# Prefetch of the second phase's first weights and hidden-half tile at the end of the first phase, with PE warm-up matmuls around the phase boundary

A Trainium2 kernel in raw Bass, reviewed for correctness before it was run.

## The reference

~~~python
import jax, jax.numpy as jnp
from jax import lax
import numpy as np
D_MODEL = 1024
BATCH = 1
SEQ = 2048
DEPTH = 1
ATT_HEADS = 8
ATT_KV_HEADS = 2
HEAD_DIM = 64
ATT_WIDTH = ATT_HEADS * HEAD_DIM
KV_WIDTH = ATT_KV_HEADS * HEAD_DIM
IDX_HEADS = 8
IDX_DIM = 64
TOPK_MAX = 256
Q_BLOCK = 128
ROPE_THETA = 500000.0
ROPE_FRACTION = 4
HG_HEADS = 4
HG_KDIM = 128
HG_VDIM = 128
HG_FWIDTH = HG_HEADS * HG_KDIM
HG_WIDTH = HG_HEADS * HG_VDIM
CHUNK = 64
MIX_WIDTH = ATT_WIDTH + HG_WIDTH
D_FF = ((-(-8 * D_MODEL // 3) + 255) // 256) * 256
NORM_EPS = 1e-6
IN_SPLITS = (ATT_WIDTH, KV_WIDTH, KV_WIDTH, IDX_HEADS * IDX_DIM, IDX_DIM, IDX_HEADS,
             HG_FWIDTH, HG_FWIDTH, HG_WIDTH, HG_WIDTH)
IN_WIDTH = sum(IN_SPLITS)
kernel_name = "hymba_dsa_hgrn2_sandwich_layer"
def rms_norm(x, gain):
    x32 = x.astype(jnp.float32)
    y = x32 * lax.rsqrt(jnp.mean(x32 * x32, axis=-1, keepdims=True) + NORM_EPS)
    return (y * gain.astype(jnp.float32)).astype(x.dtype)
def partial_rope(x, pos):
    d = x.shape[-1]
    rd = d // ROPE_FRACTION
    half = rd // 2
    inv = ROPE_THETA ** (-jnp.arange(half, dtype=jnp.float32) / half)
    ang = pos.astype(jnp.float32)[:, None] * inv[None, :]
    ang = ang.reshape((ang.shape[0],) + (1,) * (x.ndim - 3) + (half,))
    cos = jnp.cos(ang).astype(x.dtype)
    sin = jnp.sin(ang).astype(x.dtype)
    x1 = x[..., :half]
    x2 = x[..., half:rd]
    return jnp.concatenate([x1 * cos - x2 * sin, x2 * cos + x1 * sin, x[..., rd:]], axis=-1)
def split_columns(p):
    pts = []
    acc = 0
    for s in IN_SPLITS[:-1]:
        acc += s
        pts.append(acc)
    return jnp.split(p, pts, axis=-1)
def dsa_attention(q, k, v, qi, ki, wi):
    B, T = q.shape[0], q.shape[1]
    S = k.shape[1]
    topk = min(TOPK_MAX, S // 4)
    nb = T // Q_BLOCK
    key_pos = jnp.arange(S)
    group = ATT_HEADS // ATT_KV_HEADS
    def to_blocks(a):
        return jnp.swapaxes(a.reshape((B, nb, Q_BLOCK) + a.shape[2:]), 0, 1)
    qpos = jnp.arange(T).reshape(nb, Q_BLOCK)
    def block(args):
        qb, qib, wib, tpos = args
        rel = jax.nn.relu(jnp.einsum('bthd,bsd->btsh', qib, ki))
        iscore = jnp.einsum('btsh,bth->bts', rel, wib).astype(jnp.float32)
        causal = key_pos[None, :] <= tpos[:, None]
        iscore = jnp.where(causal[None], iscore, -jnp.inf)
        _, idx = lax.top_k(iscore, topk)
        valid = idx <= tpos[None, :, None]
        ksel = jax.vmap(lambda kk, ii: kk[ii])(k, idx)
        vsel = jax.vmap(lambda vv, ii: vv[ii])(v, idx)
        qg = qb.reshape(B, Q_BLOCK, ATT_KV_HEADS, group, HEAD_DIM)
        s = jnp.einsum('btgrd,btkgd->btgrk', qg, ksel).astype(jnp.float32) * (HEAD_DIM ** -0.5)
        s = jnp.where(valid[:, :, None, None, :], s, -jnp.inf)
        p = jax.nn.softmax(s, axis=-1).astype(v.dtype)
        o = jnp.einsum('btgrk,btkgd->btgrd', p, vsel)
        return o.reshape(B, Q_BLOCK, ATT_WIDTH)
    out = lax.map(block, (to_blocks(q), to_blocks(qi), to_blocks(wi), qpos))
    return jnp.swapaxes(out, 0, 1).reshape(B, T, ATT_WIDTH)
def hgrn2_chunkwise(q, k, v, logf):
    B, T, H, K = q.shape
    V = v.shape[-1]
    nc = T // CHUNK
    def chunks(a):
        return jnp.moveaxis(a.reshape(B, nc, CHUNK, H, a.shape[-1]), 1, 0)
    tri = jnp.tril(jnp.ones((CHUNK, CHUNK), dtype=bool))
    def step(state, inp):
        qc, kc, vc, gc = inp
        b = jnp.cumsum(gc, axis=1)
        o_inter = jnp.einsum('bthk,bhkv->bthv', qc * jnp.exp(b), state)
        diff = b[:, :, None] - b[:, None, :]
        decay = jnp.exp(jnp.where(tri[None, :, :, None, None], diff, -jnp.inf))
        a = jnp.einsum('bthk,bshk,btshk->bhts', qc, kc, decay)
        o_intra = jnp.einsum('bhts,bshv->bthv', a, vc)
        b_last = b[:, -1]
        new_state = jnp.exp(b_last)[..., None] * state + jnp.einsum(
            'bshk,bshv->bhkv', kc * jnp.exp(b_last[:, None] - b), vc)
        return new_state, o_inter + o_intra
    s0 = jnp.zeros((B, H, K, V), jnp.float32)
    _, o = lax.scan(step, s0, (chunks(q), chunks(k), chunks(v), chunks(logf)))
    return jnp.moveaxis(o, 0, 1).reshape(B, T, H, V)
def hgrn2_mixer(hq, hf, hi, hg, lb_param, out_gain, layer):
    B, T = hq.shape[0], hq.shape[1]
    lb = jnp.cumsum(jax.nn.softmax(lb_param.astype(jnp.float32), axis=0), axis=0)[layer]
    f = lb + (1.0 - lb) * jax.nn.sigmoid(hf.astype(jnp.float32))
    logf = jnp.log(f).reshape(B, T, HG_HEADS, HG_KDIM)
    k = (1.0 - f).reshape(B, T, HG_HEADS, HG_KDIM)
    q = jax.nn.silu(hq.astype(jnp.float32)).reshape(B, T, HG_HEADS, HG_KDIM)
    v = hi.astype(jnp.float32).reshape(B, T, HG_HEADS, HG_VDIM)
    o = hgrn2_chunkwise(q, k, v, logf)
    o = rms_norm(o, out_gain.reshape(HG_HEADS, HG_VDIM))
    o = o.reshape(B, T, HG_WIDTH) * jax.nn.silu(hg.astype(jnp.float32))
    return o.astype(hq.dtype)
def setup_inputs(seed: int = 0) -> dict:
    key = jax.random.key(seed)
    ks = jax.random.split(key, 13)
    f32 = jnp.float32
    def w(k, shape, fan_in):
        return jax.random.normal(k, shape, f32) * (fan_in ** -0.5)
    def gain(k, shape):
        return 1.0 + 0.02 * jax.random.normal(k, shape, f32)
    return {
        "x": jax.random.normal(ks[0], (BATCH, SEQ, D_MODEL), f32),
        "norm_pre_mix": gain(ks[1], (DEPTH, D_MODEL)),
        "w_in": w(ks[2], (DEPTH, D_MODEL, IN_WIDTH), D_MODEL),
        "w_out": w(ks[3], (DEPTH, MIX_WIDTH, D_MODEL), MIX_WIDTH),
        "norm_post_mix": gain(ks[4], (DEPTH, D_MODEL)),
        "hg_lower_bound": jax.random.normal(ks[5], (DEPTH + 1, HG_FWIDTH), f32),
        "hg_out_norm": gain(ks[6], (DEPTH, HG_WIDTH)),
        "norm_pre_ffn": gain(ks[7], (DEPTH, D_MODEL)),
        "w_gate": w(ks[8], (DEPTH, D_MODEL, D_FF), D_MODEL),
        "w_up": w(ks[9], (DEPTH, D_MODEL, D_FF), D_MODEL),
        "w_down": w(ks[10], (DEPTH, D_FF, D_MODEL), D_FF),
        "norm_post_ffn": gain(ks[11], (DEPTH, D_MODEL)),
    }
def reference(x, norm_pre_mix, w_in, w_out, norm_post_mix, hg_lower_bound, hg_out_norm,
              norm_pre_ffn, w_gate, w_up, w_down, norm_post_ffn):
    B, T, _ = x.shape
    pos = jnp.arange(T)
    idx_scale = (IDX_HEADS ** -0.5) * (IDX_DIM ** -0.5)
    for l in range(DEPTH):
        h = rms_norm(x, norm_pre_mix[l])
        proj = jnp.einsum('btd,de->bte', h, w_in[l])
        q, k, v, qi, ki, wi, hq, hf, hi, hg = split_columns(proj)
        q = partial_rope(q.reshape(B, T, ATT_HEADS, HEAD_DIM), pos)
        k = partial_rope(k.reshape(B, T, ATT_KV_HEADS, HEAD_DIM), pos)
        v = v.reshape(B, T, ATT_KV_HEADS, HEAD_DIM)
        qi = partial_rope(qi.reshape(B, T, IDX_HEADS, IDX_DIM), pos)
        ki = partial_rope(ki, pos)
        wi = wi * idx_scale
        att_out = dsa_attention(q, k, v, qi, ki, wi)
        hg_out = hgrn2_mixer(hq, hf, hi, hg, hg_lower_bound, hg_out_norm[l], l)
        mix = jnp.einsum('bte,ed->btd', jnp.concatenate([att_out, hg_out], axis=-1), w_out[l])
        x = x + rms_norm(mix, norm_post_mix[l])
        h2 = rms_norm(x, norm_pre_ffn[l])
        ff = jax.nn.silu(jnp.einsum('btd,df->btf', h2, w_gate[l])) * jnp.einsum('btd,df->btf', h2, w_up[l])
        ff = jnp.einsum('btf,fd->btd', ff, w_down[l])
        x = x + rms_norm(ff, norm_post_ffn[l])
    return x
_drawn_inputs = setup_inputs
def setup_inputs(seed=0):
    import zlib
    import numpy as np
    out = dict(_drawn_inputs(seed))
    spreads = {}
    factors = {'norm_post_mix': 3.496,
     'hg_out_norm': 3.459,
     'norm_pre_ffn': 3.443,
     'norm_post_ffn': 4.894}
    for name, (base, spread) in spreads.items():
        noise = np.random.default_rng([zlib.crc32(name.encode()), seed]).standard_normal(out[name].shape)
        drawn = base * np.exp(spread * noise) if base else spread * noise
        out[name] = __import__('jax').numpy.asarray(drawn.astype(out[name].dtype))
    for name, factor in factors.items():
        out[name] = (out[name] * factor).astype(out[name].dtype)
    return out
~~~

## The kernel before

This version passed the check below.

Parts that the change does not touch are left out, as marked.

~~~python
from contextlib import ExitStack
import numpy as np
import concourse.bass as bass
from concourse import mybir
F32 = mybir.dt.float32
F32R = mybir.dt.float32r
BF16 = mybir.dt.bfloat16
ALU = mybir.AluOpType
ACT = mybir.ActivationFunctionType
AX_X = mybir.AxisListType.X
P = 128
T, D = 2048, 1024
NB = T // P
KD = D // P
HEADS, KV, HD = 8, 2, 64
GROUP = HEADS // KV
ATT = HEADS * HD
IH = 8
TOPK = 256
HG, HK = 4, 128
FF = 2816
NF = FF // P
EPS = 1e-6
ROPE = 8
THETA = 500000.0
SPLITS = (512, 128, 128, 512, 64, 8, 512, 512, 512, 512)
Q0, K0, V0, QI0, KI0, WI0, HQ0, HF0, HI0, HG0 = [sum(SPLITS[:n]) for n in range(10)]
IN_W = sum(SPLITS)
CHUNKS = [(HQ0 + 342 * n, 342) for n in range(5)] + [(HQ0 + 1710, 338)] + [(338 * n, 338) for n in range(4)]
NC_IN = len(CHUNKS)
NH_IN = 6
CW = 342
W_AT = [KD * sum(w for _, w in CHUNKS[:n]) for n in range(NC_IN)]
IDX_SCALE = (IH ** -0.5) * (HD ** -0.5)
SM_SCALE = HD ** -0.5
NEG = -1.0e30
TAKEN = -3.0e38
LEVELS = (64, 32, 16, 8, 4, 2, 1)
NM = len(LEVELS) + 1
NL = len(LEVELS)
SB = 512
NS = T // SB
TS = SB // P
def shape_constants():
    t = np.arange(P)
    ident = np.eye(P, dtype=np.float32)
    sums = np.zeros((P, NM + 1, P), np.float32)
    pick = np.zeros((P, NL, P), np.float32)
# ... lines 49 to 60 left out
    rope = np.ascontiguousarray(rope.reshape(NB, P, 2, half).transpose(1, 0, 2, 3))
    return dict(c_ident=ident, c_sums=sums, c_pick=pick, c_causal=causal, c_rope=rope)
class Carried:
    def __init__(self, nc, ctx):
        def sb(name, shape):
            return ctx.enter_context(nc.sbuf_tensor(name, shape, F32))
        self.ident = sb("ident", [P, P])
        self.causal = sb("causal", [P, P])
        self.rope = sb("rope", [P, T // P, 2, ROPE])
        self.xt = sb("xt", [P, 3, D])
        flat = self.xt.rearrange("p n d -> p (n d)")
        self.row = flat[:, 0:2 * HQ0].rearrange("p (n d) -> p n d", n=2)
        self.rt = flat[:, 2 * HQ0:2 * HQ0 + 4 * (KV + HEADS) * ROPE].rearrange("p (n h d) -> p n h d", n=4, d=ROPE)
        self.const_in = ctx.enter_context(nc.semaphore("c_const_in"))
        self.row_in = [ctx.enter_context(nc.semaphore(f"c_row_in{n}")) for n in range(2)]
def turned_rows(g, eng, link, kept, rt, b):
    eng.wait_ge(kept.row_in[b % 2], 16 * (b // 2 + 1))
    r = kept.row[:, b % 2, :]
    for c0, n_heads in ((Q0, HEADS + KV), (QI0, IH + 1)):
        x = r[:, c0:c0 + n_heads * HD].rearrange("p (h d) -> p h d", d=HD)
        x1, x2 = x[:, :, 0:ROPE], x[:, :, ROPE:2 * ROPE]
        cos = kept.rope[:, b, 0:1, :].broadcast_to([P, n_heads, ROPE])
        sin = kept.rope[:, b, 1:2, :].broadcast_to([P, n_heads, ROPE])
        for n, (xx, cs) in enumerate(((x1, cos), (x2, sin), (x2, cos), (x1, sin))):
            last = g.tensor_tensor(rt[:, n, 0:n_heads, :], xx, cs, ALU.mult)
        link(last)
        g.tensor_tensor(x1, rt[:, 0, 0:n_heads, :], rt[:, 1, 0:n_heads, :], ALU.subtract)
        link(g.tensor_tensor(x2, rt[:, 2, 0:n_heads, :], rt[:, 3, 0:n_heads, :], ALU.add))
def project_hgrn_phase(nc, a, proj_d, mix_d, kept):
    HG_COLS, AT_COLS = list(range(NH_IN)), list(range(NH_IN, NC_IN))
    PASSES = [(0, HG_COLS), (0, AT_COLS), (1, HG_COLS), (2, HG_COLS), (2, AT_COLS), (3, HG_COLS),
              (3, AT_COLS), (1, AT_COLS)]
    chunks = [(s, col) for s, cols in PASSES for col in cols]
    NPROD = 4 * len(chunks)
# ... lines 95 to 98 left out
    SLOTS = 9
# ... lines 100 to 102 left out
    for i in range(4):
        uses_tile[i] = i
    for c in range(1, len(chunks)):
        if chunks[c][0] != chunks[c - 1][0]:
            for i, (load, norm) in enumerate(((-20, -11), (-18, -9), (-16, -7), (-4, -2))):
                e = len(tiles)
                tiles.append(4 * chunks[c][0] + i)
                turned_after[4 * c - 4 + i] = e
# ... lines 111 to 113 left out
    NT = len(tiles)
    with ExitStack() as ctx:
        def sb(name, shape, dt=F32):
            return ctx.enter_context(nc.sbuf_tensor(name, shape, dt))
        def psum(name, shape):
            return ctx.enter_context(nc.psum_tensor(name, shape, F32))
        def sem(name):
            return ctx.enter_context(nc.semaphore("p_" + name))
# ... lines 122 to 126 left out
        stage = sb("stage", [P, 2, 2, CW])
        xt = kept.xt
        gain = sb("gain_in", [P, D])
        ident = kept.ident
        ss = sb("ss_p", [P, 4])
        var = sb("var_p", [P, 4])
# ... lines 133 to 166 left out
        SA = psum("SA_p", [P, 2, 1024])
        PJ = psum("PJ", [P, 3, 512])
        SD = psum("SD", [P, 512])
# ... lines 170 to 207 left out
        def pair(key):
            return SA[:, use[key] % 2, :]
        def wait_pair_read(eng, n):
            done = reader[:n + 1].count(reader[n])
            eng.wait_ge(sa_free_act if reader[n] == "act" else sa_free_dve, done)
        def wait_pair_free(eng, key):
            if use[key] >= 2:
# ... lines 215 to 232 left out
        H_ROW = dict(q=0, f=512, i=1024, g=1536)
        block = ctx.enter_context(nc.Block())
        @block.sync
        def _(sp):
# ... lines 237 to 240 left out
            def load_w(c, u):
                if c >= 1:
                    sp.wait_ge(w_lo_ready, 2 * (c - 1) + u + 1)
                at, half = W_AT[chunks[c][1]], KD // 2 * width(c)
                sp.dma_start(w_raw[:, half_of(c, u)], a["w_in"][:, at + u * half:at + (u + 1) * half]).then_inc(w_in[u], 16)
            def store(n):
                sp.wait_ge(staged, n + 2)
                c0, w = CHUNKS[chunks[chunk_of(n)][1]]
                t = 4 * chunks[chunk_of(n)][0] + n % 4
                rows = proj_d[t * P:(t + 2) * P, c0:c0 + w].rearrange("(i p) e -> p i e", p=P)
                sp.dma_start(rows, stage[:, n // 2 % 2, :, 0:w]).then_inc(stored[n // 2 % 2], 16)
            def load_row(b):
                if b >= 2:
                    sp.wait_ge(ho_done, HG * (b - 1))
                    sp.wait_ge(gg_ready, b - 1)
                sp.wait_ge(stored[b % 4 // 2], 16 * rows_at[b // 4])
                sp.dma_start(row[:, b % 2, :], proj_d[b * P:(b + 1) * P, HQ0:IN_W]).then_inc(row_in[b % 2], 16)
            row_before = [max(4 * rows_at[b // 4], begin[b - 1] + begin[b - 1] % 2 if b >= 2 else 0) for b in range(NB)]
            load_x(0)
            sp.dma_start(gain[:], a["norm_pre_mix"].broadcast_to([P, D])).then_inc(first_in, 16)
            sp.dma_start(ident[:], a["c_ident"]).then_inc(first_in, 16)
            load_w(0, 0)
            load_w(0, 1)
            load_x(1)
            load_x(2)
            sp.dma_start(am[:].rearrange("p a m t -> p (a m t)")[:, 0:(NM + 1) * P], a["c_sums"].rearrange("p m t -> p (m t)"))\
              .then_inc(const_in, 16)
            sp.dma_start(pick[:], a["c_pick"]).then_inc(const_in, 16)
            for n in range(2):
                sp.dma_start(lb[:, n, :], a["hg_lower_bound"][n:n + 1, :].broadcast_to([P, 512])).then_inc(const_in, 16)
            sp.dma_start(g_hg[:], a["hg_out_norm"].broadcast_to([P, 512])).then_inc(const_in, 16)
            load_x(3)
            load_w(1, 0)
            load_w(1, 1)
            for n in range(0, NPROD, 2):
                for e in loaded_at.get(n, []):
                    load_x(e)
                for b in range(NB):
                    if row_before[b] == n:
                        load_row(b)
                if chunk_of(n) + 2 < NPROD // 4:
                    load_w(chunk_of(n) + 2, n % 4 // 2)
                if n == 148:
                    wait_pair_full(sp, ("xT", NT - 1))
                    sp.dma_start(kept.causal[:], a["c_causal"]).then_inc(kept.const_in, 16)
                    sp.dma_start(kept.rope[:], a["c_rope"]).then_inc(kept.const_in, 16)
                    for b in range(2):
                        sp.dma_start(kept.row[:, b, 0:HQ0], proj_d[b * P:(b + 1) * P, 0:HQ0]).then_inc(kept.row_in[b], 16)
                store(n)
            for half in stored:
                sp.wait_ge(half, 16 * NPROD // 4)
            sp.wait_ge(mix_stored, 16 * NB)
        @block.gpsimd
        def _(pool):
            g = nc.gpsimd
            link = linker(pool, pool_step)
            link(g.memset(mhalf[:], -0.5))
            def root(t):
                s = slice(t % 4, t % 4 + 1)
                pool.wait_ge(ss_ready, t + 1)
                link(g.tensor_scalar(var[:, s], ss[:, s], 1.0 / D, EPS, ALU.mult, ALU.add))
                g.tensor_tensor(rstd[:, s], var[:, s], mhalf[:, 0:1], ALU.pow).then_inc(rstd_ready, 1)
            def dense(first, end):
                for n in range(first, end):
                    if n in normed_at:
                        root(normed_at[n])
            def norm(b):
                pool.wait_ge(hss_ready, b + 1)
                if b >= 1:
                    pool.wait_ge(hg_half, b)
                link(g.tensor_scalar(hvar[:], hss[:], 1.0 / HK, EPS, ALU.mult, ALU.add))
                g.tensor_tensor(hrstd[:], hvar[:], mhalf[:], ALU.pow).then_inc(hrstd_ready, 1)
# ... lines 313 to 320 left out
            norm(NB - 1)
            dense(begin[NB], NPROD)
        @block.scalar
        def _(act):
# ... lines 325 to 336 left out
            def next_hi(c, u):
                act.wait_ge(w_in[u], 16 * (c + 1))
                e = half_of(c, u)
                s.activation(w_hi[:, c % 2, e], w_raw[:, e], ACT.Copy).then_inc(w_hi_ready, 1)
            def highs_behind(n):
                if n % 4 < 2 and chunk_of(n) + 1 < NPROD // 4:
                    next_hi(chunk_of(n) + 1, n % 4)
            def evacuate(n):
# ... lines 345 to 385 left out
            def squares(b):
                act.wait_ge(ho_done, HG * (b + 1))
                if b >= 1:
                    act.wait_ge(hg_half, b)
                s.activation(osb[:], heads(SD[:]), ACT.Copy).then_inc(ho_out, 1)
                act.wait_ge(ho_out, b + 1)
# ... lines 392 to 394 left out
            def store_mix(b):
                act.wait_ge(hg_half, b + 1)
                act.dma_start(mix_d[b * P:(b + 1) * P, ATT:D], mix[:]).then_inc(mix_stored, 16)
            square(0)
            square(1)
# ... lines 400 to 441 left out
        def _(dve):
# ... lines 443 to 487 left out
            def output_gate(b):
                z = row[:, b % 2, H_ROW["g"]:H_ROW["g"] + 512]
                if b >= 1:
                    dve.wait_ge(hg_half, b)
                link(v.scalar_tensor_tensor(gg[:], sig[:, 2, :], 1.0, z, ALU.add, ALU.mult))
                v.tensor_tensor(gg[:], gg[:], g_hg[:], ALU.mult).then_inc(gg_ready, 1)
# ... lines 494 to 528 left out
            def hgrn_half(b):
                dve.wait_ge(hrstd_ready, b + 1)
                dve.wait_ge(gg_ready, b + 1)
                if b >= 1:
                    dve.wait_ge(mix_stored, 16 * b)
                for h in range(HG):
                    last = v.scalar_tensor_tensor(mix[:, h * HK:(h + 1) * HK], osb[:, h, :], hrstd[:, h:h + 1],
                                                  gg[:, h * HK:(h + 1) * HK], ALU.mult, ALU.mult)
                last.then_inc(hg_half, 1)
            link(v.memset(state[:], 0.0))
            dve.wait_ge(first_in, 32)
# ... lines 540 to 565 left out
            for b in range(NB):
# ... lines 567 to 592 left out
                dense(slot_end(b, 7), slot_end(b, 8))
            dve.wait_ge(kept.const_in, 2 * 16)
            scratch = decay[:].rearrange("p a m t -> p (a m t)")[:, 0:4 * (KV + HEADS) * ROPE]
            turned_rows(v, dve, link, kept, scratch.rearrange("p (n h d) -> p n h d", n=4, d=ROPE), 0)
# ... lines 597 to 599 left out
        def _(pe):
# ... lines 601 to 651 left out
            def levels(b, h):
# ... lines 653 to 656 left out
                for m in range(NL):
                    last = t.matmul(out[:, m, :], ke[:, h % 2, m, :], qe[:, h % 2, m, :], start=True, stop=True)
                last.then_inc(sa_full, 1)
            def carried(b, h):
# ... lines 661 to 669 left out
            def key_values(b):
# ... lines 671 to 673 left out
                for h in range(HG):
                    last = t.matmul(pair(key)[:, h * HK:(h + 1) * HK], khat[:, h * HK:(h + 1) * HK], v[:, h, :],
                                    start=True, stop=True)
                last.then_inc(sa_full, 1)
            pe.wait_ge(first_in, 32)
# ... lines 679 to 697 left out
                dense(slot_end(b, 4), slot_end(b, 5))
                decays(b, 3)
                output(b, 0)
                dense(slot_end(b, 5), slot_end(b, 6))
                levels(b, 2)
                carried(b, 2)
                output(b, 1)
                dense(slot_end(b, 6), slot_end(b, 7))
                levels(b, 3)
                carried(b, 3)
                key_values(b)
                output(b, 2)
                dense(slot_end(b, 7), slot_end(b, 8))
            output(NB - 1, 3)
            dense(begin[NB], NPROD)
EARLY = tuple(range(1, NS)) + (0,)
LAST = NS - 1
GROUPS = [(f, min(f + 4, NF)) for f in range(0, NF, 4)]
NG = len(GROUPS)
HID = 5
NU = 2 * 4 + 4 * NF + 2 * NF
RING = 8
SPLIT_KEPT = (1, 2, 3)
def mixer_phase(nc, a, proj_d, mix_d, x1_d, split_d, out, kept):
    NK = lambda b: (b + 1) * P
    NCH = lambda b: -(-NK(b) // 512)
    pairs_of = lambda b: -(-NK(b) // 1024)
    FIRST_TWO = min(b for b in range(NB) if pairs_of(b) == 2)
    asked, answered = (1, 4, 7), (2, 5, 8)
    SEARCH = {(0, "A"): (0,), (0, "B"): (1,), (1, "A"): (2,), (2, "A"): (3,), (2, "B"): (4,), (3, "A"): (5,), (4, "A"): (6,),
              (4, "B"): (7,), (5, "A"): (8,), (6, "A"): (9,), (6, "B"): (10,), (7, "A"): (11,)}
    LATE_SEARCH = {(3, "B"): (0, 1), (4, "A"): (2,), (4, "B"): (3, 4), (5, "A"): (5,), (5, "B"): (6, 7),
# ... lines 730 to 734 left out
    COUNTS = len(asked)
    items = []
    for s in EARLY:
        items += [("half", s, i) for i in range(TS)]
        items += [("part", s, 1, n, i) for n in range(2) for i in range(TS)]
    OUTS = [(n, i) for pair_of in range(0, TS, 2) for n in range(2) for i in (pair_of, pair_of + 1)]
    for s in range(NS):
        outs = [("out", s, 0, n, i) for n, i in OUTS]
        if s == 0:
            items += [("turn", 0, 0), ("turn", 0, 1)] + outs[:4]
            FIRST = len(items)
# ... lines 746 to 753 left out
        for g, (f0, f1) in enumerate(GROUPS):
# ... lines 755 to 759 left out
            for n in range(2):
                for i in range(TS):
                    items.append(("down", s, g, n, i))
    at = {x: n for n, x in enumerate(items)}
    def ends_up(x, m):
        return x[0] == "up" and x[3] == m and x[4:] in ((1,), (1, 1))
# ... lines 766 to 768 left out
    for x in items:
        if x[0] in ("half", "turn", "gap"):
            h_order[x] = len(h_order)
        if x[0] != "gap":
            done_count[x] = len(done_count) + 1
# ... lines 774 to 860 left out
    BESIDE = {"half": 0.5, "turn": 0.5, "gap": 0.5}
    PARTS_FROM = slots.index(("A", 0, 0))
    fills, done = {}, 0
    for s in range(-1, NS - 1):
# ... lines 865 to 875 left out
        for k in window:
# ... lines 877 to 881 left out
            fills[k] = (first, done)
        assert done == last + 1
    with ExitStack() as ctx:
        def sb(name, shape, dt=F32):
            return ctx.enter_context(nc.sbuf_tensor(name, shape, dt))
        def sb_two(name, shape, raw_name, raw_shape):
            at = -(-nc.sbuf_base // 32) * 32
            rounded = sb(name, shape, F32R)
            return rounded, nc.alloc_sbuf_tensor_at(raw_name, raw_shape, F32, offset=at)
        def psum(name, shape):
            return ctx.enter_context(nc.psum_tensor(name, shape, F32))
        def sem(name):
            return ctx.enter_context(nc.semaphore("m_" + name))
        ident, causal, row = kept.ident, kept.causal, kept.row
        wis = sb("wis", [P, 2, IH])
        KT, acc_last = sb_two("KT", [P, 3, T], "acc_last", [P, 6, D])
        V = sb("V", [P, NB, KV * HD])
# ... lines 899 to 915 left out
        top8 = sb("top8", [P, 8])
        want8 = sb("want8", [P, 8])
        use8 = sb("use8", [P, 8], mybir.dt.uint8)
        prob = sb("prob", [P, 2, T])
        mnp = sb("mnp", [P, HEADS, 2])
        nmx = sb("nmx", [P, HEADS])
        den = sb("den", [P, HEADS])
        rden = sb("rden", [P, HEADS])
        pT = sb("pT", [P, 2, 512])
        rel = prob[:, 0, :].rearrange("p (n k) -> p n k", n=2)
        h_at = -(-nc.sbuf_base // 32) * 32
        h_hi = sb("h2_hi", [P, KD, SB], F32R)
        h_lo = sb("h2_lo", [P, KD, SB], F32R)
        share_a = nc.alloc_sbuf_tensor_at("share_a", [P, 2, D], F32, offset=h_at + 4 * KD // 2 * SB)
        share_b = nc.alloc_sbuf_tensor_at("share_b", [P, 2, D], F32, offset=h_at + 4 * KD * SB + 4 * KD // 2 * SB)
        w_two, w_land = sb_two("wd", [P, RING, 2, SB], "wd_land", [P, RING, 2, SB])
        w_hi, w_lo, w_raw = w_two[:, :, 0, :], w_two[:, :, 1, :], w_land[:, :, 1, :]
        hid, tile = sb_two("hid", [P, HID, 2, SB], "tile", [P, HID, D])
        act_up = sb("act_up", [P, 2, SB])
        acc = sb("acc", [P, TS, D])
        gain = sb("gain", [P, D])
        ss = sb("ss_d", [P, 12])
        var = sb("var_d", [P, 12])
        rstd = sb("rstd_d", [P, 12])
        mhalf = sb("mhalf_d", [P, 1])
        SA = psum("SA", [P, 2, 1024])
        SC = psum("SC", [P, 512])
        PJ = psum("PJ_d", [P, 3, 512])
        row_in = kept.row_in
        pool_step, dve_step = sem("pool_step"), sem("dve_step")
        iota_ready = sem("iota_ready")
        rows_ready, value0_ready = sem("rows_ready"), sem("value0_ready")
        hi_out = sem("hi_out")
        doubled = {"q": sem("q_doubled"), "qi": sem("qi_doubled")}
        sa_full = sem("sa_full")
        sa_free_act, sa_free_dve, pt_ready = sem("sa_free_act"), sem("sa_free_dve"), sem("pt_ready")
        rel_read = sem("rel_read")
        bias_ready = sem("bias_ready")
        mid_ready, counted = sem("mid_ready"), sem("counted")
        left_ready, left_max = sem("left_ready"), sem("left_max")
        nmx_ready, prob_ready = sem("nmx_ready"), sem("prob_ready")
        pv_done = sem("pv_done")
        att_half = sem("att_half")
        stored = sem("stored")
        piece_done, pj_act, pj_dve = sem("piece_done"), sem("pj_act"), sem("pj_dve")
        w_in = [sem(f"w_in{n}") for n in range(RING)]
        w_hi_ready, w_lo_ready = sem("w_hi_ready"), sem("w_lo_ready")
        split_stored = [sem(f"split_stored{n}") for n in range(RING)]
        mix_in = [sem("mix_in0"), sem("mix_in1")]
        half_in = {s: sem(f"half_in{s}") for s in EARLY}
        part_stored = [sem(f"part_stored{n}") for n in range(TS)]
        part_in = [sem(f"part_in{n}") for n in range(TS)]
        share_added = sem("share_added")
        x_in = [sem(f"x_in{n}") for n in range(TS)]
        back_in = [sem(f"back_in{n}") for n in range(TS)]
        g_ffn_in, g_mix_in, g_out_in = sem("g_ffn_in"), sem("g_mix_in"), sem("g_out_in")
        tanh_ready, hid_hi_ready, hid_lo_ready = sem("tanh_ready"), sem("hid_hi_ready"), sem("hid_lo_ready")
        ss_ready, rstd_ready = sem("ss_ready"), sem("rstd_ready")
        x1_ready, xn_ready = sem("x1_ready"), sem("xn_ready")
        h_hi_ready, h_lo_ready = sem("h_hi_ready"), sem("h_lo_ready")
        out_ready = sem("out_ready")
        x1_stored = [sem(f"x1_stored{n}") for n in range(TS)]
        out_stored = [sem(f"out_stored{n}") for n in range(TS)]
        use, reader, pt_order, idx_order, hi_order = {}, [], {}, {}, {}
        def enter(key, who):
            use[key] = len(reader)
            reader.append(who)
        def enter_openings(b, h):
            for key in openings(b, h):
                hi_order[key] = len(hi_order)
                enter(key, "dve")
                if key[0] == "qi":
# ... lines 988 to 998 left out
        for b in range(NB):
            for c in range(pairs_of(b + 1) if 2 <= b + 1 < NB else 0):
                for h in range(IH):
                    idx_order[b + 1, c, h] = len(idx_order)
                    enter(("idx", b + 1, c, h), "act")
                    enter_slot(("i", b, c, h))
            enter_scores(b, 0)
            enter_slot(("s", b))
            for h in range(HEADS):
# ... lines 1008 to 1011 left out
                for p in range(pairs_of(b)):
                    for c in range(2 * p, min(2 * p + 2, NCH(b))):
                        pt_order[b, h, c] = len(pt_order)
                    enter(("pT", b, h, p), "pt")
                    enter_slot(("BC"[p], b, h))
        TAIL = (done, len(items))
        enter_items(*TAIL)
        def pair(key):
            return SA[:, use[key] % 2, :]
        def rows_of(key):
            return HD if key[0] == "keys" else P
# ... lines 1023 to 1044 left out
        def wait_pair_full(eng, key):
            eng.wait_ge(sa_full, use[key] + 1)
        def wait(eng, semaphore, value):
            if value > 0:
                eng.wait_ge(semaphore, value)
        def wait_piece(eng, x):
            eng.wait_ge(piece_done, done_count[x])
# ... lines 1052 to 1063 left out
        LAST_STEP = len(items) + 4
# ... lines 1065 to 1074 left out
        X_HOME, BACK_HOME = (E0, E1, L0, L1), (E2, L0, L1, E0)
        HALF_AT = {s: n % 2 * (KD // 2) for n, s in enumerate(EARLY)}
# ... lines 1077 to 1096 left out
        def _(sp):
# ... lines 1098 to 1104 left out
            def store(b):
                sp.wait_ge(att_half, b + 1)
                sp.dma_start(mix_d[b * P:(b + 1) * P, 0:ATT], pT[:, mix_slot(b), :]).then_inc(stored, 16)
            def load_unit(u):
                kind = units[u][0]
                if u >= RING:
                    wait_piece(sp, items[unit_last[u - RING]])
                if u - RING in stored_no:
                    sp.wait_ge(split_stored[u % RING], 16 * stored_no[u - RING])
                if u not in split_no:
                    first = keeper(u)
                    sp.wait_ge(split_stored[first % RING], 16 * stored_no[first])
                    at = kept_at[(kind,) + units[u][2:]]
                    sp.dma_start(w_two[:, u % RING].bitcast(F32), split_d[at]).then_inc(w_in[u % RING], 16)
                    return
                to = w_raw[:, u % RING, :]
                if kind == "up":
                    f, m, half = units[u][2:]
                    c0 = m * D + half * SB
                    sp.dma_start(to, a["w_gu"][f, :, c0:c0 + SB]).then_inc(w_in[u % RING], 16)
                else:
                    g, n, j = units[u][2:]
                    k = 4 * g + j
                    src = a["w_down" if kind == "down" else "w_out"]
                    sp.dma_start(to, src[k * P:(k + 1) * P, n * SB:(n + 1) * SB]).then_inc(w_in[u % RING], 16)
            def store_split(u):
                sp.wait_ge(w_lo_ready, split_no[u] + 1)
                at = kept_at[(units[u][0],) + units[u][2:]]
                sp.dma_start(split_d[at], w_two[:, u % RING].bitcast(F32)).then_inc(split_stored[u % RING], 16)
            def load_halves(s):
                if EARLY.index(s) >= 2:
                    wait_piece(sp, ("half", EARLY[EARLY.index(s) - 2], TS - 1))
                to = tile[:, 0:TS, HALF_AT[s] * P:HALF_AT[s] * P + D - ATT]
                rows = mix_d[TS * s * P:TS * (s + 1) * P, ATT:D].rearrange("(i p) e -> p i e", p=P)
                sp.dma_start(to, rows).then_inc(half_in[s], 16)
            def store_part(s, i):
                t = TS * s + i
# ... lines 1142 to 1153 left out
            def load_mix(s, i):
                t = TS * s + i
                sp.wait_ge(stored, 16 * (t + 1))
                if s == 0:
                    wait_piece(sp, ("half", EARLY[-1], TS - 1))
                sp.dma_start(tile[:, mix_home(i), 0:ATT], mix_d[t * P:(t + 1) * P, 0:ATT]).then_inc(mix_in[i % 2], 16)
            def load_x(s, i):
                t = TS * s + i
# ... lines 1162 to 1178 left out
            def after(n):
# ... lines 1180 to 1183 left out
                if x == ("part", s, 1, 0, 0) and EARLY.index(s) + 2 < NS:
                    load_halves(EARLY[EARLY.index(s) + 2])
                if x == (("turn", LAST, 0) if s == LAST else ("down", s, NG - 1, 0, 0)):
                    for i in range(TS if s == LAST or added_later(s + 1) else 0):
                        load_part(s if s == LAST else s + 1, i)
                if x == ("part", EARLY[-1], 1, 1, 0):
                    load_mix(0, 0)
                    load_mix(0, 1)
# ... lines 1192 to 1226 left out
                        load_mix(s + 1, 1)
                    load_back(s, 0)
                    if s == LAST:
                        load_back(s, 3)
                if x == ("down", s, NG - 1, 1, TS - 1):
                    wait_piece(sp, x)
                    load_back(s, 1)
                    load_back(s, 2)
                for u in loads_after.get(n, []):
                    load_unit(u)
                for u in stores_after.get(n, []):
                    store_split(u)
            def fill(key):
                for n in range(*fills.get(key, (0, 0))):
                    after(n)
            for u in range(RING):
                if u == 2:
                    load_halves(EARLY[0])
                if u == 4:
                    load_halves(EARLY[1])
                load_unit(u)
            for b in range(NB):
                if b + 2 < NB:
                    load_att(b + 2)
                if b >= 1:
                    store(b - 1)
                if b == TS:
                    wait_piece(sp, ("turn", 0, 1))
                    load_mix(0, 3)
                for c in range(pairs_of(b + 1) if 2 <= b + 1 < NB else 0):
                    for h in range(IH):
                        fill(("i", b, c, h))
                fill(("s", b))
# ... lines 1260 to 1270 left out
            sp.wait_ge(stored, 16 * NB)
            for r in range(RING):
                sp.wait_ge(split_stored[r], 16 * users[r])
            for i in range(TS):
# ... lines 1275 to 1277 left out
        def _(pool):
            g = nc.gpsimd
            link = linker(pool, pool_step)
            def prep(b):
                turned_rows(g, pool, link, kept, kept.rt, b)
                r = row[:, b % 2, :]
                if b >= 4:
# ... lines 1285 to 1291 left out
            g.iota(iota8[:], [[1, 8]], base=0, channel_multiplier=0,
                   allow_small_or_imprecise_dtypes=True).then_inc(iota_ready, 1)
            def root(n):
                c = slice(n % 12, n % 12 + 1)
# ... lines 1296 to 1328 left out
        def _(act):
# ... lines 1330 to 1385 left out
            def split_unit(u):
                act.wait_ge(w_in[u % RING], 16 * (u // RING + 1))
                s_.activation(w_hi[:, u % RING, :], w_raw[:, u % RING, :], ACT.Copy).then_inc(w_hi_ready, 1)
            def square(n, i):
                wait(act, ss_ready, n - 1)
# ... lines 1391 to 1400 left out
            def evict(x):
# ... lines 1402 to 1408 left out
                if half == 0 and x[0] == "part" and EARLY.index(s) >= 1:
                    act.wait_ge(part_stored[i], 16 * EARLY.index(s))
                if half == 0 and x[0] == "down":
                    act.wait_ge(xn_ready, TS * s + i + 1)
# ... lines 1413 to 1485 left out
        def _(dve):
# ... lines 1487 to 1614 left out
            def split_unit(u):
                dve.wait_ge(w_hi_ready, split_no[u] + 1)
                v.tensor_tensor(w_lo[:, u % RING, :], w_raw[:, u % RING, :], w_hi[:, u % RING, :].bitcast(F32), ALU.subtract).then_inc(w_lo_ready, 1)
            def turned_low(x, k0, k1):
                dve.wait_ge(h_hi_ready, h_order[x] + 1)
# ... lines 1620 to 1628 left out
            def hidden(x):
# ... lines 1630 to 1634 left out
                if f >= HID:
                    wait_piece(dve, ("down", s, (f - HID) // 4, 1, TS - 1))
                wait_piece_read(dve, ("up", s, f, 1))
                v.tensor_scalar(hid[:, f % HID, 0, :], au, 0.5, None, ALU.mult).then_inc(hid_hi_ready, 1)
                dve.wait_ge(hid_hi_ready, NF * s + f + 1)
                v.scalar_tensor_tensor(hid[:, f % HID, 1, :], au, 0.5, hid[:, f % HID, 0, :].bitcast(F32),
# ... lines 1641 to 1740 left out
        def _(pe):
# ... lines 1742 to 1786 left out
            def values(b, h, p):
                g = h // GROUP
                for c in range(2 * p, min(2 * p + 2, NCH(b))):
# ... lines 1790 to 1798 left out
                    last.then_inc(pv_done, 1)
            def turn(x, rows):
                if x[0] == "gap":
                    take(x)
# ... lines 1803 to 1807 left out
            def item(n):
                x = items[n]
                s = x[1]
                if x[0] == "half":
                    pe.wait_ge(half_in[s], 16)
                    turn(x, tile[:, x[2], HALF_AT[s] * P:])
                if x[0] == "turn":
# ... lines 1815 to 1821 left out
                for u in units_of(x):
# ... lines 1823 to 1825 left out
                    elif unit_first[v] == n:
                        pe.wait_ge(w_in[v % RING], 16 * (v // RING + 1))
                bank = piece[bank_of(x)]
                if bank >= 3 and not (x[0] == "up" and 1 in x[4:]):
                    wait_piece_read(pe, pieces[bank - 3])
                to = PJ[:, bank % 3, :]
                if x[0] == "up":
                    f, m, second = x[2:5]
                    part = x[5] if f == 0 else None
                    tok = slice(0, SB) if part is None else slice(part * SB // 2, (part + 1) * SB // 2)
                    if f == 0 and m == 0 and second == 0:
                        wait_pair_read(pe, use["gap", s, 2 * part + 1])
                    r = unit_no[x[:5]] % RING
                    for c in range(4 * second, 4 * second + 4):
                        w = slice((c % 4) * P, (c % 4 + 1) * P)
# ... lines 1841 to 1856 left out
                for k in parts:
                    if x[0] == "down" and half == 0 and i == 0:
                        pe.wait_ge(hid_lo_ready, NF * s + k + 1)
                    r = unit_no[x[0], 0 if x[0] == "part" else s, g, half, k - parts[0]] % RING
                    if x[0] == "down":
                        hi, lo = hid[:, k % HID, 0, tok], hid[:, k % HID, 1, tok]
                    else:
                        at_k = HALF_AT[s] + k - parts[0] if x[0] == "part" else k
                        hi, lo = h_hi[:, at_k, tok], h_lo[:, at_k, tok]
                    t.matmul(to, hi, w_hi[:, r, :], start=(k == parts[0]), stop=False)
                    t.matmul(to, hi, w_lo[:, r, :], start=False, stop=False)
                    last = t.matmul(to, lo, w_hi[:, r, :], start=False, stop=(k == parts[-1]))
                last.then_inc(piece_done, 1)
            def fill(key):
                for n in range(*fills.get(key, (0, 0))):
                    item(n)
            for key in openings(-1, 0):
                open_split(key)
            for b in range(NB):
                if 2 <= b + 1 < NB:
                    wait_pair_read(pe, use["keys", b + 1])
                    pe.wait_ge(doubled["qi"], b)
                    for c in range(pairs_of(b + 1)):
                        for h in range(IH):
                            idx(b + 1, c, h)
                            fill(("i", b, c, h))
                wait_pair_read(pe, use["keys", b])
                pe.wait_ge(doubled["q"], b + 1)
                scores(b, 0)
                fill(("s", b))
                for h in range(HEADS):
                    if h + 1 < HEADS:
                        scores(b, h + 1)
                    for key in openings(b, h):
# ... lines 1891 to 1906 left out
            for n in range(*TAIL):
                item(n)
def layout_in(w_in):
    w = w_in.reshape(KD, P, IN_W).transpose(1, 0, 2)
    return np.concatenate([w[:, :, c:c + n].reshape(P, KD * n) for c, n in CHUNKS], 1)
def layout_gu(w_gate, w_up):
    w = np.stack([w_gate, w_up]).reshape(2, KD, P, NF, P)
    return np.ascontiguousarray(w.transpose(3, 2, 0, 1, 4)).reshape(NF, P, 2 * KD * P)
def build(nc, a, out):
    proj_d = nc.dram_tensor("proj_d", [T, IN_W], F32, kind="Internal").ap()
    mix_d = nc.dram_tensor("mix_d", [T, D], F32, kind="Internal").ap()
    ctx = ExitStack()
    kept = Carried(nc, ctx)
    project_hgrn_phase(nc, a, proj_d, mix_d, kept)
    x1_d = nc.dram_tensor("x1_d", [T, D], F32, kind="Internal").ap()
    split_d = nc.dram_tensor("split_d", [NU, P, 2, SB], F32, kind="Internal").ap()
    mixer_phase(nc, a, proj_d, mix_d, x1_d, split_d, out, kept)
    ctx.close()
_INS = ["x", "norm_pre_mix", "w_in", "w_out", "norm_post_mix", "hg_lower_bound", "hg_out_norm",
        "norm_pre_ffn", "w_gu", "w_down", "norm_post_ffn"]
def kernel(**inputs):
# ... lines 1928 to 1938 left out
    a = {n: nc.dram_tensor(f"in_{n}", v.shape, mybir.dt.from_np(v.dtype), kind="ExternalInput").ap()
         for n, v in arrays.items()}
    out = nc.dram_tensor("out_y", (1, T, D), F32, kind="ExternalOutput").ap()
# ... lines 1942 to 1945 left out
~~~

## The change

The change hides the start-up latency of the mixer phase. At the end of the projection phase, once the last HGRN block has been gated, the sync queue loads the first four `w_out` units and the first super-block's HGRN half straight into the addresses that `wd` and `tile` will hold in the next phase. The semaphores that announce these loads move into `Carried`, so the next phase waits on them as before. Short runs of identity matmuls at the end of the first phase and the start of the second keep the PE array active and its clock released.

~~~diff
--- before.py
+++ after.py
@@ -72,8 +72,14 @@
         self.row = flat[:, 0:2 * HQ0].rearrange("p (n d) -> p n d", n=2)
         self.rt = flat[:, 2 * HQ0:2 * HQ0 + 4 * (KV + HEADS) * ROPE].rearrange("p (n h d) -> p n h d", n=4, d=ROPE)
         self.const_in = ctx.enter_context(nc.semaphore("c_const_in"))
         self.row_in = [ctx.enter_context(nc.semaphore(f"c_row_in{n}")) for n in range(2)]
+        self.w_in = [ctx.enter_context(nc.semaphore(f"c_w_in{n}")) for n in range(RING)]
+        self.half_in = ctx.enter_context(nc.semaphore("c_half_in"))
+def keep_busy(t, out, ident, n):
+    for _ in range(n):
+        t.matmul(out, ident, ident, start=True, stop=True)
+WD_AT, TILE_AT, LOADED_EARLY = 150400, 183168, 4
 def turned_rows(g, eng, link, kept, rt, b):
     eng.wait_ge(kept.row_in[b % 2], 16 * (b // 2 + 1))
     r = kept.row[:, b % 2, :]
     for c0, n_heads in ((Q0, HEADS + KV), (QI0, IH + 1)):
@@ -254,8 +260,19 @@
                     sp.wait_ge(ho_done, HG * (b - 1))
                     sp.wait_ge(gg_ready, b - 1)
                 sp.wait_ge(stored[b % 4 // 2], 16 * rows_at[b // 4])
                 sp.dma_start(row[:, b % 2, :], proj_d[b * P:(b + 1) * P, HQ0:IN_W]).then_inc(row_in[b % 2], 16)
+            wd_early = nc.alloc_sbuf_tensor_at("wd_early", [P, RING, 2, SB], F32, offset=WD_AT)
+            tile_early = nc.alloc_sbuf_tensor_at("tile_early", [P, HID, D], F32, offset=TILE_AT)
+            def load_ahead():
+                sp.wait_ge(hg_half, NB)
+                sp.wait_ge(mix_stored, 16 * (NB - 1))
+                at = TS * EARLY[0] * P
+                rows = mix_d[at:at + TS * P, ATT:D].rearrange("(i p) e -> p i e", p=P)
+                sp.dma_start(tile_early[:, 0:TS, 0:D - ATT], rows).then_inc(kept.half_in, 16)
+                for u in range(LOADED_EARLY):
+                    k = KD // 2 + u
+                    sp.dma_start(wd_early[:, u, 1, :], a["w_out"][k * P:(k + 1) * P, 0:SB]).then_inc(kept.w_in[u], 16)
             row_before = [max(4 * rows_at[b // 4], begin[b - 1] + begin[b - 1] % 2 if b >= 2 else 0) for b in range(NB)]
             load_x(0)
             sp.dma_start(gain[:], a["norm_pre_mix"].broadcast_to([P, D])).then_inc(first_in, 16)
             sp.dma_start(ident[:], a["c_ident"]).then_inc(first_in, 16)
@@ -285,8 +302,10 @@
                     sp.dma_start(kept.causal[:], a["c_causal"]).then_inc(kept.const_in, 16)
                     sp.dma_start(kept.rope[:], a["c_rope"]).then_inc(kept.const_in, 16)
                     for b in range(2):
                         sp.dma_start(kept.row[:, b, 0:HQ0], proj_d[b * P:(b + 1) * P, 0:HQ0]).then_inc(kept.row_in[b], 16)
+                if n == NPROD - 2:
+                    load_ahead()
                 store(n)
             for half in stored:
                 sp.wait_ge(half, 16 * NPROD // 4)
             sp.wait_ge(mix_stored, 16 * NB)
@@ -709,8 +728,11 @@
                 output(b, 2)
                 dense(slot_end(b, 7), slot_end(b, 8))
             output(NB - 1, 3)
             dense(begin[NB], NPROD)
+            for n in (len(reader) - 2, len(reader) - 1):
+                wait_pair_read(pe, n)
+            keep_busy(t, SA[:, 0, 0:P], ident[:], 24)
 EARLY = tuple(range(1, NS)) + (0,)
 LAST = NS - 1
 GROUPS = [(f, min(f + 4, NF)) for f in range(0, NF, 4)]
 NG = len(GROUPS)
@@ -927,10 +949,12 @@
         h_hi = sb("h2_hi", [P, KD, SB], F32R)
         h_lo = sb("h2_lo", [P, KD, SB], F32R)
         share_a = nc.alloc_sbuf_tensor_at("share_a", [P, 2, D], F32, offset=h_at + 4 * KD // 2 * SB)
         share_b = nc.alloc_sbuf_tensor_at("share_b", [P, 2, D], F32, offset=h_at + 4 * KD * SB + 4 * KD // 2 * SB)
+        assert -(-nc.sbuf_base // 32) * 32 == WD_AT
         w_two, w_land = sb_two("wd", [P, RING, 2, SB], "wd_land", [P, RING, 2, SB])
         w_hi, w_lo, w_raw = w_two[:, :, 0, :], w_two[:, :, 1, :], w_land[:, :, 1, :]
+        assert -(-nc.sbuf_base // 32) * 32 == TILE_AT
         hid, tile = sb_two("hid", [P, HID, 2, SB], "tile", [P, HID, D])
         act_up = sb("act_up", [P, 2, SB])
         acc = sb("acc", [P, TS, D])
         gain = sb("gain", [P, D])
@@ -957,13 +981,14 @@
         pv_done = sem("pv_done")
         att_half = sem("att_half")
         stored = sem("stored")
         piece_done, pj_act, pj_dve = sem("piece_done"), sem("pj_act"), sem("pj_dve")
-        w_in = [sem(f"w_in{n}") for n in range(RING)]
+        w_in = kept.w_in
         w_hi_ready, w_lo_ready = sem("w_hi_ready"), sem("w_lo_ready")
         split_stored = [sem(f"split_stored{n}") for n in range(RING)]
         mix_in = [sem("mix_in0"), sem("mix_in1")]
-        half_in = {s: sem(f"half_in{s}") for s in EARLY}
+        half_in = {s: sem(f"half_in{s}") for s in EARLY[1:]}
+        half_in[EARLY[0]] = kept.half_in
         part_stored = [sem(f"part_stored{n}") for n in range(TS)]
         part_in = [sem(f"part_in{n}") for n in range(TS)]
         share_added = sem("share_added")
         x_in = [sem(f"x_in{n}") for n in range(TS)]
@@ -1238,11 +1263,10 @@
                     store_split(u)
             def fill(key):
                 for n in range(*fills.get(key, (0, 0))):
                     after(n)
-            for u in range(RING):
-                if u == 2:
-                    load_halves(EARLY[0])
+            assert units[0:LOADED_EARLY] == [("part", 0, 1, 0, u) for u in range(LOADED_EARLY)]
+            for u in range(LOADED_EARLY, RING):
                 if u == 4:
                     load_halves(EARLY[1])
                 load_unit(u)
             for b in range(NB):
@@ -1871,8 +1895,9 @@
                 for n in range(*fills.get(key, (0, 0))):
                     item(n)
             for key in openings(-1, 0):
                 open_split(key)
+            keep_busy(t, SC[:, 0:P], ident[:], 28)
             for b in range(NB):
                 if 2 <= b + 1 < NB:
                     wait_pair_read(pe, use["keys", b + 1])
                     pe.wait_ge(doubled["qi"], b)
~~~

## The check

The check is the build for the chip, then a run in the instruction-level simulator with its race detector on. The run must end, and the outputs must be finite and agree with the reference within bounds. The ways it can end:

A. it passes
B. a data race: two accesses to the same memory (SBUF, PSUM or DRAM) that nothing orders, a PSUM bank conflict among them
C. a semaphore race: a wait that different increments can meet, or an increment or clear that is not ordered with a wait and can change what the wait sees
D. deadlock or hang: instructions wait on each other for ever, whether the build finds the cycle, the simulator stops, or the run times out
E. NaN or inf turns up in an output or on the way
F. wrong values: finite, but they differ from the reference by more than the check allows
G. a read of memory that was never written or still holds another tile's data, or an access out of bounds
H. the build refuses the kernel: no space, an operand or instruction that the hardware rules do not allow, or a check of the builder such as low-precision accumulation
I. the chip stops the program with an error

## The review, before the run

**SBUF written early (highest risk).** `load_ahead` writes into addresses that still belong to the projection phase.
- `wd_early[:, u, 1, :]` for u = 0..3 covers four 2 KiB pieces between 152448 and 166784.
- `tile_early[:, 0:TS, 0:512]` covers four 2 KiB pieces between 183168 and 197504.

The dense buffers must lie below these, because pieces 158 and 159 may still be running. `Carried` takes 14336 bytes. If the five hidden lines before `stage` are `h_hi` and `h_lo` (32768 together), `w_raw` (10944) and doubled `w_hi`/`w_lo` (43776), the total is 101824. Counted from the start of `Carried`, `stage` ends at 107296, `gain` at 111392, and the small `ss`/`var`/`rstd` lie just above. Both end well below 150400, so `stage` and `gain` are untouched.

Everything above should be HGRN data. `sp.wait_ge(hg_half, NB)` orders its last uses:
- PE's last `output` raises `ho_done`. ACT's squares raise `hss_ready`. Pool's `norm(NB-1)` raises `hrstd_ready`. DVE's `hgrn_half` waits for that.
- The `decay` scratch of `turned_rows` precedes two hidden DVE lines, which fit `hgrn_half(NB - 1)` and the last `dense`.
- Pool's `root` reads of `mhalf` precede the products counted by `staged`, which `store(156)` has already waited for.

**Least trusted place.** The last `store_mix` reads `mix` from SBUF after the same `hg_half` value, and `load_ahead` waits only for `16 * (NB - 1)`. If `mix` lay in one of the eight written pieces, this would be a race. Its address is hidden. HGRN buffers need roughly 75 KB above 152448, and the writes stop at 197504. A gate output declared late would sit well above that.

**DRAM.** The loaded rows are 512..1023, columns 512..1023, stored by blocks 4..7. DVE already waited `16 * b` on `mix_stored` before each `hgrn_half(b)`. So 240 has been reached before the sixteenth store is issued, and the wait is unambiguous. The sixteenth store writes rows 1920 and up.

**Progress.** There are 40 chunks, so `NPROD` = 160 and `load_ahead` runs at n = 158. DVE's `turned_rows` needs the loads issued at n = 148, earlier on the same queue. Pieces 158 and 159 need the stage half freed by `store(154)`, which is also earlier. No cycle.

**Semaphore counts.** `kept.w_in[0..3]` get 16 from phase one, and slots 4..7 get 16 from `range(LOADED_EARLY, RING)`. Readers wait `16 * (u // RING + 1)`, so the first wait is 16 in every slot. `half_in[EARLY[0]]` gets 16 once, and its old load is removed. DMA completion crossing the block boundary already has a precedent in `kept.row_in[1]`.

**Contents.** Unit ("part", 0, 1, 0, u) gives k = 4·1 + u and columns 0:512; `load_ahead` uses `KD // 2 + u` and `0:SB`. `HALF_AT[1]` is 0, so the tile destination matches `load_halves`. The unit order is asserted.

**Addresses.** `TILE_AT - WD_AT` = 32768 = 8·2·512·4. Both addresses are asserted against `sbuf_base`, so drift would be refused at build. Overlaid allocation already works this way in `sb_two` and `share_a`.

**PSUM.** In phase one the identity matmuls write `SA[:, 0, 0:P]` after waiting for the readers of the last two uses, which cover both slots. This is PE's first wait on those two readers, and it would hang if DVE skipped its last `level3` or `key_values` read. PE issues `levels(b, 3)` and `key_values(b)` for every b, so matching reads are expected.

In phase two they write `SC`. The openings appear to use only the SA pairs, and the first real use of `SC` should be `values(0, ...)`, later on PE. The Trainium skill's PSUM page says a matmul with the first flag clears written bits over its whole bank; no accumulation group is open in either bank. `ident` is loaded before either run and never rewritten. Shapes are 128×128 fp32.

**Numerics.** No real result depends on the identity products.

Chances: A 77%, B 11%, C 2%, D 4%, E 0.5%, F 1.5%, G 1%, H 2.5%, I 0.5%.

Forecast: A

## The result

The version read memory that it had not written, or went out of bounds.

~~~text
RuntimeError: Attempt to read data for sbuf tensor wd_land_9681 (id: 89) accessed memory that's potentially conflicting with
  - wd_early_52 (line 264, 
~~~

## The repair

A later version passed the same check. Against the failing version:

~~~diff
--- before.py
+++ after.py
@@ -54,37 +54,39 @@
     sums[:, NM - 1] = u <= tt
     sums[:, NM] = u > tt
     causal = np.where(tt <= u, 0.0, NEG).astype(np.float32)
     half = ROPE
     inv = THETA ** (-np.arange(half, dtype=np.float32) / np.float32(half))
     ang = np.arange(T, dtype=np.float32)[:, None] * inv[None, :].astype(np.float32)
     rope = np.stack([np.cos(ang), np.sin(ang)], 1).astype(np.float32)
     rope = np.ascontiguousarray(rope.reshape(NB, P, 2, half).transpose(1, 0, 2, 3))
     return dict(c_ident=ident, c_sums=sums, c_pick=pick, c_causal=causal, c_rope=rope)
+WD_AT, TILE_AT, LOADED_EARLY = 150400, 183168, 4
 class Carried:
     def __init__(self, nc, ctx):
         def sb(name, shape):
             return ctx.enter_context(nc.sbuf_tensor(name, shape, F32))
         self.ident = sb("ident", [P, P])
         self.causal = sb("causal", [P, P])
         self.rope = sb("rope", [P, T // P, 2, ROPE])
         self.xt = sb("xt", [P, 3, D])
         flat = self.xt.rearrange("p n d -> p (n d)")
         self.row = flat[:, 0:2 * HQ0].rearrange("p (n d) -> p n d", n=2)
         self.rt = flat[:, 2 * HQ0:2 * HQ0 + 4 * (KV + HEADS) * ROPE].rearrange("p (n h d) -> p n h d", n=4, d=ROPE)
         self.const_in = ctx.enter_context(nc.semaphore("c_const_in"))
         self.row_in = [ctx.enter_context(nc.semaphore(f"c_row_in{n}")) for n in range(2)]
         self.w_in = [ctx.enter_context(nc.semaphore(f"c_w_in{n}")) for n in range(RING)]
+        self.w_land = nc.alloc_sbuf_tensor_at("wd_land", [P, RING, 2, SB], F32, offset=WD_AT)
+        self.tile = nc.alloc_sbuf_tensor_at("tile", [P, HID, D], F32, offset=TILE_AT)
         self.half_in = ctx.enter_context(nc.semaphore("c_half_in"))
 def keep_busy(t, out, ident, n):
     for _ in range(n):
         t.matmul(out, ident, ident, start=True, stop=True)
-WD_AT, TILE_AT, LOADED_EARLY = 150400, 183168, 4
 def turned_rows(g, eng, link, kept, rt, b):
     eng.wait_ge(kept.row_in[b % 2], 16 * (b // 2 + 1))
     r = kept.row[:, b % 2, :]
     for c0, n_heads in ((Q0, HEADS + KV), (QI0, IH + 1)):
         x = r[:, c0:c0 + n_heads * HD].rearrange("p (h d) -> p h d", d=HD)
         x1, x2 = x[:, :, 0:ROPE], x[:, :, ROPE:2 * ROPE]
         cos = kept.rope[:, b, 0:1, :].broadcast_to([P, n_heads, ROPE])
         sin = kept.rope[:, b, 1:2, :].broadcast_to([P, n_heads, ROPE])
         for n, (xx, cs) in enumerate(((x1, cos), (x2, sin), (x2, cos), (x1, sin))):
@@ -255,29 +257,27 @@
                 t = 4 * chunks[chunk_of(n)][0] + n % 4
                 rows = proj_d[t * P:(t + 2) * P, c0:c0 + w].rearrange("(i p) e -> p i e", p=P)
                 sp.dma_start(rows, stage[:, n // 2 % 2, :, 0:w]).then_inc(stored[n // 2 % 2], 16)
             def load_row(b):
                 if b >= 2:
                     sp.wait_ge(ho_done, HG * (b - 1))
                     sp.wait_ge(gg_ready, b - 1)
                 sp.wait_ge(stored[b % 4 // 2], 16 * rows_at[b // 4])
                 sp.dma_start(row[:, b % 2, :], proj_d[b * P:(b + 1) * P, HQ0:IN_W]).then_inc(row_in[b % 2], 16)
-            wd_early = nc.alloc_sbuf_tensor_at("wd_early", [P, RING, 2, SB], F32, offset=WD_AT)
-            tile_early = nc.alloc_sbuf_tensor_at("tile_early", [P, HID, D], F32, offset=TILE_AT)
             def load_ahead():
                 sp.wait_ge(hg_half, NB)
                 sp.wait_ge(mix_stored, 16 * (NB - 1))
                 at = TS * EARLY[0] * P
                 rows = mix_d[at:at + TS * P, ATT:D].rearrange("(i p) e -> p i e", p=P)
-                sp.dma_start(tile_early[:, 0:TS, 0:D - ATT], rows).then_inc(kept.half_in, 16)
+                sp.dma_start(kept.tile[:, 0:TS, 0:D - ATT], rows).then_inc(kept.half_in, 16)
                 for u in range(LOADED_EARLY):
                     k = KD // 2 + u
-                    sp.dma_start(wd_early[:, u, 1, :], a["w_out"][k * P:(k + 1) * P, 0:SB]).then_inc(kept.w_in[u], 16)
+                    sp.dma_start(kept.w_land[:, u, 1, :], a["w_out"][k * P:(k + 1) * P, 0:SB]).then_inc(kept.w_in[u], 16)
             row_before = [max(4 * rows_at[b // 4], begin[b - 1] + begin[b - 1] % 2 if b >= 2 else 0) for b in range(NB)]
             load_x(0)
             sp.dma_start(gain[:], a["norm_pre_mix"].broadcast_to([P, D])).then_inc(first_in, 16)
             sp.dma_start(ident[:], a["c_ident"]).then_inc(first_in, 16)
             load_w(0, 0)
             load_w(0, 1)
             load_x(1)
             load_x(2)
             sp.dma_start(am[:].rearrange("p a m t -> p (a m t)")[:, 0:(NM + 1) * P], a["c_sums"].rearrange("p m t -> p (m t)"))\
@@ -945,22 +945,22 @@
         rden = sb("rden", [P, HEADS])
         pT = sb("pT", [P, 2, 512])
         rel = prob[:, 0, :].rearrange("p (n k) -> p n k", n=2)
         h_at = -(-nc.sbuf_base // 32) * 32
         h_hi = sb("h2_hi", [P, KD, SB], F32R)
         h_lo = sb("h2_lo", [P, KD, SB], F32R)
         share_a = nc.alloc_sbuf_tensor_at("share_a", [P, 2, D], F32, offset=h_at + 4 * KD // 2 * SB)
         share_b = nc.alloc_sbuf_tensor_at("share_b", [P, 2, D], F32, offset=h_at + 4 * KD * SB + 4 * KD // 2 * SB)
         assert -(-nc.sbuf_base // 32) * 32 == WD_AT
-        w_two, w_land = sb_two("wd", [P, RING, 2, SB], "wd_land", [P, RING, 2, SB])
+        w_two, w_land = sb("wd", [P, RING, 2, SB], F32R), kept.w_land
         w_hi, w_lo, w_raw = w_two[:, :, 0, :], w_two[:, :, 1, :], w_land[:, :, 1, :]
         assert -(-nc.sbuf_base // 32) * 32 == TILE_AT
-        hid, tile = sb_two("hid", [P, HID, 2, SB], "tile", [P, HID, D])
+        hid, tile = sb("hid", [P, HID, 2, SB], F32R), kept.tile
         act_up = sb("act_up", [P, 2, SB])
         acc = sb("acc", [P, TS, D])
         gain = sb("gain", [P, D])
         ss = sb("ss_d", [P, 12])
         var = sb("var_d", [P, 12])
         rstd = sb("rstd_d", [P, 12])
         mhalf = sb("mhalf_d", [P, 1])
         SA = psum("SA", [P, 2, 1024])
         SC = psum("SC", [P, 512])
~~~

## Which parts matter

Each of these was run through the same check:

- only the part of the repair at lines 63 to 63 (from `class Carried:`) of the failing version: read memory that it had not written, or went out of bounds, as before
- only the part of the repair at lines 77 to 77 (from `self.half_in = ctx.enter_context(nc.semaphore("c_half_in"))`) of the failing version: read memory that it had not written, or went out of bounds, as before
- the repair without its part at lines 81 to 81 (from `WD_AT, TILE_AT, LOADED_EARLY = 150400, 183168, 4`) of the failing version: passed the check
- the repair without its part at lines 264 to 265 (from `wd_early = nc.alloc_sbuf_tensor_at("wd_early", [P, RING, 2, SB], F32, `) of the failing version: passed the check
- the repair without its part at lines 954 to 957 (from `w_two, w_land = sb_two("wd", [P, RING, 2, SB], "wd_land", [P, RING, 2,`) of the failing version: read memory that it had not written, or went out of bounds, as before

## Why

**The fault.** The same bytes of SBUF are written under one tensor name and read under another. Phase one allocates `wd_early` at `offset=WD_AT` (line 264, the line in the message), and `load_ahead` fills it: `sp.dma_start(wd_early[:, u, 1, :], ...).then_inc(kept.w_in[u], 16)` for u = 0..3. Phase two then makes a second tensor at the same address: `sb_two("wd", [P, RING, 2, SB], "wd_land", [P, RING, 2, SB])`. Its `w_raw` is `w_land[:, :, 1, :]`.

The change also removes the phase-two loads of those four units, since the loop became `for u in range(LOADED_EARLY, RING)`. So for units 0..3 nothing has written through `wd_land` when its first reader arrives. In the code shown, that reader is ACT in `split_unit`. It waits `act.wait_ge(w_in[u % RING], 16 * (u // RING + 1))`, which is 16 for these units. The early DMA supplies those 16, so the wait passes. It then reads `w_raw[:, u % RING, :]`. DVE's `split_unit` reads the same bytes only after `w_hi_ready`.

The simulator finds bytes that `wd_early` owns under a read of `wd_land`, and refuses the read. The addresses, contents and semaphores agree. Only the ownership of the bytes does not.

**Why the older overlays passed.** `wd` and `wd_land` also share memory, but in the weight code shown each byte is read through the tensor that last wrote it. `load_unit` writes raw units through `w_raw` and reloads kept splits through `w_two[:, u % RING].bitcast(F32)`. The engines then read through the matching name.

**The repair.** `wd_land` and `tile` are allocated once, in `Carried`. `load_ahead` writes `kept.w_land` and `kept.tile`, and the mixer phase takes `w_land = kept.w_land` and `tile = kept.tile`. Writer and reader now hold one tensor.

The runs of parts bear this out:
- Adding the allocations alone (line 77) fails as before, because nothing uses them.
- The repair without lines 954 to 957 fails as before: phase two again makes its own `wd_land` and reads through it.
- The repair without the removal at 264 to 265 passes. An unused overlapping `wd_early` does no harm, so overlap of allocations alone is not the objection.
- The constants at line 63 do not help alone, and the repair that leaves the old definition at line 81 passes. Moving them is tidying.

The two changed `dma_start` destinations were not run on their own. That the weight destination is needed follows from the code.

**Cure or silence.** The DMAs, offsets, waits and increments are the same before and after. The repair corrects what the checker believes about ownership; it does not change which bytes move or when. It does not switch the check off.

**Unrelated lines.** `keep_busy`, the drain waits in front of it, the semaphores moved to `Carried`, the waits in `load_ahead` and the two asserts all remain in the passing version.

**Not settled.** `tile_early` and `tile` have the same pattern: PE reads `tile` in the `half` items, and the first `load_halves` was removed. The message, cut short as printed, names only the weights. No run repairs one pair without the other. The message does not name the reading instruction.

## On a chip

Probably only the checker objects: the early DMA puts the right rows at the very addresses that phase two reads, and the reader waits for the full count of 16. The Trainium skill's SBUF page describes an engine operand as a start address with steps and counts, so no tensor name reaches the engine. The repaired version, with the same transfers and waits, passed in the simulator; nothing shown was run on a chip.

## The review in hindsight

The step that went wrong is "Overlaid allocation already works this way in `sb_two` and `share_a`." It took a shared address as enough. It did not check whether any existing overlay is read through a name other than the one that wrote it.

For the weights, the visible code answers that. `load_unit` lands raw data through `w_raw` and `split_unit` reads it through `w_raw`. Kept splits, which are read through `w_hi` and `w_lo`, are loaded through `w_two[:, u % RING].bitcast(F32)`, not through `w_land`. The change was the first among these weight paths to write as `wd_early` and read as `wd_land`, with the matching `load_unit` calls removed.

The other precedent, "DMA completion crossing the block boundary already has a precedent in `kept.row_in[1]`", pointed at the answer. The data behind it is `kept.row`, a view of a tensor held in `Carried` and used by both phases.

The review proved that address, contents and counts agreed, and those findings stand. It never asked which tensor owned the bytes, and gave G 1%.

Its least trusted place, the last `store_mix` against the early writes, was not the fault: the repaired version keeps the same waits and offsets and passed with the race detector on.

## What to carry to other kernels

When a load is moved to an earlier phase, check that the tensor written there is the very tensor read later, not a second one placed at the same address. The simulator follows ownership of bytes by tensor, so equal offsets, right contents and a full semaphore count do not make the read legal there. Before trusting an existing overlay as precedent, list for each byte which name writes it last and which name reads it. A buffer that crosses phases belongs in the object that both phases hold.
